# A change to a kernel

A Trainium2 kernel in raw Bass. Each change is traced through the code before it is run; then its result is given, and at the end why.

## The inputs

From the reference program:

~~~python
D_MODEL = 1024
BATCH = 1
SEQ = 256
DEPTH = 2
PLE_DIM = 256
MLA_HEADS = 8
MLA_NOPE = 64
MLA_ROPE = 32
MLA_V = 64
MLA_QK = MLA_NOPE + MLA_ROPE
MLA_Q_LORA = 384
MLA_KV_LORA = 128
ROPE_THETA = 10000.0
Q_BLOCK = 128
FNET_GROUPS = 4
GQA_Q_HEADS = 8
GQA_KV_HEADS = 2
GQA_GROUP = GQA_Q_HEADS // GQA_KV_HEADS
GQA_HEAD_DIM = 64
WINDOW = 128
WIN_BLOCK = 128
FFN_DIM = -(-8 * D_MODEL // (3 * 256)) * 256
RMS_EPS = 1e-6
IN_SPLITS = (MLA_Q_LORA, MLA_KV_LORA, MLA_ROPE,
             GQA_Q_HEADS * GQA_HEAD_DIM, GQA_KV_HEADS * GQA_HEAD_DIM, GQA_KV_HEADS * GQA_HEAD_DIM,
             D_MODEL, D_MODEL, D_MODEL)
IN_COLS = sum(IN_SPLITS)
N_HEADS = 16
HEAD_DIM = 64
ATTN_DIM = N_HEADS * HEAD_DIM
ROT_DIM = HEAD_DIM // 4
ROPE_THETA_2 = 500000.0
D_FF = 2816
FFN_RESIDUAL_WEIGHT = 0.5
N_A_LAYERS = DEPTH // 2
N_B_LAYERS = DEPTH - N_A_LAYERS
DILATION_PAIRS = ((128, 1), (512, 4), (2048, 16))
MOBA_BLOCK = 256
MOBA_TOPK = 3
MOBA_Q_CHUNK = 32
def setup_inputs(seed=0):
    out = dict(first_inputs(seed))
    for name, value in second_inputs(seed + 1).items():
        if name != "x":
            out[name + "_2"] = value
    return out
def setup_inputs(seed=0):
    import zlib
    import numpy as np
    out = dict(_drawn_inputs(seed))
    spreads = {}
    factors = {'mla_q_norm': 3.635,
     'gqa_sink': 5.743,
     'ffn1_norm_2': 8.0,
     'mix_norm_2': 8.0,
     'ffn2_norm_2': 8.0,
     'kv_norm_2': 8.0,
     'final_norm_2': 2.727}
    for name, (base, spread) in spreads.items():
        noise = np.random.default_rng([zlib.crc32(name.encode()), seed]).standard_normal(out[name].shape)
        drawn = base * np.exp(spread * noise) if base else spread * noise
        out[name] = __import__('jax').numpy.asarray(drawn.astype(out[name].dtype))
    for name, factor in factors.items():
        out[name] = (out[name] * factor).astype(out[name].dtype)
    return out
~~~

## The kernel

This version passes the check below. Parts that the changes do not touch are left out, as marked.

~~~python
import math
from collections import namedtuple
from contextlib import ExitStack
import numpy as np
import concourse.bass as bass
from concourse import mybir
P = 128
S = 256
T = S // P
D = 1024
DT = D // P
DEPTH = 2
# ... lines 13 to 29 left out
CH = 256
NCH = FFN // CH
# ... lines 32 to 34 left out
SLOTS = 3
# ... lines 36 to 59 left out
TURN1 = runs(("v", 4), ("v", 2), ("a", 2), ("v", 2), ("av", 4), ("a", 16), ("v", 2),
             ("v", 4), ("v", 4), ("v", 2), ("a", 2), ("v", 4))
TN_MIX, TN_C, TN_QC, TN_KC, TN_Q, TN_K, TN_HEAD, TN_P, TN_MERGE, TN_FFN, TN_HID, TN_PLE = (
    0, 4, 6, 8, 10, 14, 18, 34, 36, 40, 44, 48)
TURNS_FFN = 2 * T
TURN_FFN2 = (("v", 4 + T), ("a", T))
TURN2 = runs(*TURN_FFN2, ("v", 4), ("a", 4), ("v", 4), ("a", 16), *TURN_FFN2, ("v", 4),
             *TURN_FFN2, ("v", 4), ("v", 4), ("a", 4), ("a", 16), *TURN_FFN2)
TURN_HI1 = runs(("1", 6), ("0", 28), ("1", 12), ("0", 2), ("1", 4))
HI_FFN2 = (("1", 4 + T), ("0", T))
TURN_HI2 = runs(*HI_FFN2, ("1", 4), ("0", 24), *HI_FFN2, ("1", 4), *HI_FFN2, ("1", 4), ("0", 24), *HI_FFN2)
assert len(TURN_HI1) == len(TURN1) and len(TURN_HI2) == len(TURN2)
SCORE1 = runs(("a", H1), ("v", H1))
SCORE2 = runs(("v", 2 * H2))
CLASSES = {
    "half": (HALF1, HALF2),
    "turn": (TURN1, TURN2),
    "score": (SCORE1, SCORE2),
    "gu": ("v" * (2 * NCH), "v" * (2 * NCH * 4)),
    "pair": ("v" * H1, "v" * H2),
}
PROBS = 3
WARM_SHORT, WARM_LONG, WARM_START = 6, 3, 18
AHEAD_ONE, AHEAD_TWO = 6, 3
BASE = 1
BY_DMA = ("landed", "gain_in", "aux_in")
PER_LAYER = dict(
    landed=32 * UNITS1 // SLOTS, hi=UNITS1, lo=UNITS1,
    half_done=len(HALF1), turn_done=len(TURN1), score_done=2 * H1, gu_done=2 * NCH, pair_done=H1,
    half_hi=3 * FGROUPS, mirror_hi=FGROUPS, mirror_lo=FGROUPS, turn_hi=TURN_HI1.count("1"), pair_hi=H1,
    squared=14, inverse=14, gain_in=48, aux_in=32, silu=T + NCH,
    hidden_hi=NCH, hidden_lo=NCH, times=2 * NCH, low_half=2 * NCH, last_sum=CH // P, spread=T,
    h_ready=6, c_ready=2, x_ready=6, e_ready=2, merged=2,
    q_ready=1, k_ready=1, kc_ready=1, shift=2 * H1, expd=H1, probs=2 * H1, alibi=H1,
    v_link=39, g_link=16, trig=1,
)
for _c, (_one, _) in CLASSES.items():
    for _e in SPIN:
        PER_LAYER[f"{_c}_read_{_e}"] = _one.count(_e)
PER_CHUNK = dict(landed=32, hi=3, lo=3, used=2, gu_done=2, gu_read_v=2, silu=1, hidden_hi=1, hidden_lo=1,
                 times=2, low_half=2)
def unit_ends():
    used = 0
    def plain(n):
        nonlocal used
        out = [("used", used + i + 1) for i in range(n)]
        used += n
        return out
    def wide(units, hf):
        return [*plain(units - 1), ("half_done", hf + 2)]
# ... lines 110 to 116 stand in the diff
        one += [*plain(1), ("half_done", HF_Z + 2 * c + 2)]
    one += [("half_done", HF_UQ + 2), ("half_done", HF_UQ + 4), ("half_done", HF_UKV + 2)]
    one += [("half_done", HF_F + 3 * FGROUPS)]
    for c in range(4):
        one += [*plain(1), ("half_done", HF_GB + 2 * c + 2)]
    for units, hf in ((4, HF_GA), (2, HF_BA), (4, HF_GC), (2, HF_BC),
                      (4, HF_OUT), (1, HF_PROJ)):
        one += wide(units, hf)
    one += ffn(0, HF_DOWN) + wide(4, HF_PG)
    assert len(one) == UNITS1
    per_layer, used = used, 0
    def values(hf):
        return [*wide(2, hf), *wide(2, hf + 2)]
    two = ffn(0, 0) + wide(4, 2) + wide(4, 4) + values(6) + wide(4, 10)
    two += ffn(2 * NCH, 12) + wide(4, 14) + ffn(4 * NCH, 16)
    two += wide(4, 18) + values(20) + wide(4, 24) + ffn(6 * NCH, 26)
    return one, two, per_layer
ENDS1, ENDS2, PER_LAYER["used"] = unit_ends()
class Ready:
    def __init__(self, before=None, amid=None, rest=None, seam=False, rows_first=False):
        self.before = before or (lambda t, kt: None)
        self.amid = amid or (lambda t, kt: None)
        self.rest = rest or (lambda t, kt: None)
        self.seam = seam
        self.rows_first = rows_first
AT_ONCE = Ready()
Head = namedtuple("Head", "score_bank score turn output_bank output")
class Place:
    def __init__(self):
        self.layer = None
        self.chunk = None
    def at(self, name, n):
        key = {"landed": "landed", "gain_in": "gain_in"}.get(name.rstrip("0123456789"), name)
        per = PER_LAYER[key]
        if self.layer is None:
            v = DEPTH * per + n
        elif n >= 0:
            v = self.layer * per + n
        else:
            assert DEPTH == 2
            v = self.layer * (per + n)
        if self.chunk is not None:
            v = v + self.chunk * PER_CHUNK[key]
        return v if key in BY_DMA else v + BASE
    def read(self, cls, k):
        one, two = CLASSES[cls]
        if self.layer is None and k >= 0:
            return two[k], f"{cls}_read_{two[k]}", two[: k + 1].count(two[k])
        if k >= 0:
            return one[k], f"{cls}_read_{one[k]}", one[: k + 1].count(one[k])
        e = one[len(one) + k]
        return e, f"{cls}_read_{e}", one[: len(one) + k + 1].count(e) - one.count(e)
    def end_of(self, u):
        if self.layer is None and u >= 0:
            return ENDS2[u]
        if u >= UNITS1:
            name, n = ENDS1[u - UNITS1]
            assert ENDS1[u - UNITS1] == ENDS2[u - UNITS1]
            return name, n + PER_LAYER[name]
        if u >= 0:
            return ENDS1[u]
        name, n = ENDS1[UNITS1 + u]
        return name, n - PER_LAYER[name]
def two_blocks(nc, A, out):
    ctx = ExitStack()
    with ctx:
# ... lines 183 to 187 left out
        raw = sb("raw", [P, SLOTS, UW])
        whi = sb("whi", [P, SLOTS, UW], F32R)
        wlo = sb("wlo", [P, SLOTS, UW], F32R)
# ... lines 191 to 195 left out
        hid = sb("hid", [P, T, CH])
        hid_hi = sb("hid_hi", [P, CH // P, S], F32R)
        hid_lo = sb("hid_lo", [P, CH // P, S], F32R)
        prob = sb("prob", [P, PROBS, T, S])
        tail = under("tail", [P, 2, CH // P, S], F32R)
# ... lines 201 to 266 left out
        def scale_places(w):
            flat = q2[:, 0, :] if w.layer is None else dist_at
            return (flat[:, 0:S], flat[:, S:2 * S].rearrange("p (t n) -> p t n", t=T),
                    flat[:, 2 * S:4 * S].rearrange("p (j n) -> p j n", j=CH // P))
        sems = {}
        def sem(name):
            if name not in sems:
                sems[name] = ctx.enter_context(nc.semaphore(name))
            return sems[name]
        counted = [sem(name) for name in PER_LAYER if name not in BY_DMA]
        landed = [sem(f"landed{s}") for s in range(SLOTS)]
        s_in = {n: sem(f"in_{n}") for n in ("x0", "x1", "gain", "pos", "const", "mask", "out", "out_r")}
        s_setup = sem("setup")
        s_setup_g = sem("setup_g")
        s_parts = sem("parts")
        s_ident = sem("ident_ready")
        s_first_hi = sem("first_hi")
        s_end_left = sem("end_left")
        s_end_added = sem("end_added")
        s_end_squared = sem("end_squared")
        s_end_gained = sem("end_gained")
        s_end_result = sem("end_result")
        blk = ctx.enter_context(nc.Block())
        def u_view(buf, u, kts, cols):
            return buf[:, u % SLOTS, 0:kts * cols].rearrange("p (k n) -> p k n", k=kts)
        def unit_words(u):
            if u < U_UQ:
                c = u // 2
                return 4 * (Z_CUTS[c + 1] - Z_CUTS[c])
            if u < U_UKV:
                return 3 * (H1 * QK // 2)
            return {U_UKV: 1024, U_DFT: 2 * 3 * FCOLS}.get(u, UW)
        @blk.sync
        def _(sp):
            w = Place()
            def load(u, parts):
                sp.wait_ge(sem("lo"), w.at("lo", u - SLOTS + 1))
                assert len(parts) == 2
                for dst, src in parts:
                    sp.dma_start(dst, src).then_inc(landed[u % SLOTS], 16)
            def block(name, li, k0, kts, n0, cols):
                src = A[name][bass.ds(li, 1), k0 * P:(k0 + kts) * P, n0:n0 + cols]
                return src.rearrange("a (k p) n -> p (a k) n", p=P)
            def wide(u, name, li, k0, n0=0):
                v = u_view(raw, u, 2, D)
                load(u, [(v[:, k:k + 1, :], block(name, li, k0 + k, 1, n0, D)) for k in range(2)])
            def ffn_units(u, names, li):
                wg, wu, wd = names
                def gu(u, k0, n0):
                    v = raw[:, u % SLOTS, :].rearrange("p (k g n) -> p k g n", k=4, g=2)
                    parts = []
                    for g, name in enumerate((wg, wu)):
                        src = A[name][bass.ds(li, 1), k0 * P:(k0 + 4) * P, bass.ds(n0, CH)]
                        parts.append((v[:, :, g, :], src.rearrange("a (k p) n -> p (a k) n", p=P)))
                    load(u, parts)
                def down(u, row0):
                    v = u_view(raw, u, 2, D)
                    parts = []
                    for k in range(2):
                        src = A[wd][bass.ds(li, 1), bass.ds(row0 + k * P, P), :]
                        parts.append((v[:, k, :], src.rearrange("a p n -> p (a n)")))
                    load(u, parts)
                gu(u, 0, 0)
                gu(u + 1, 4, 0)
# ... lines 331 to 338 stand in the diff
                gu(last + 1, 4, (NCH - 1) * CH)
                down(last + 2, (NCH - 2) * CH)
                down(last + 3, (NCH - 1) * CH)
            sp.dma_start(xs[:, 0, :], A["x"][0, 0:P, :]).then_inc(s_in["x0"], 16)
            with sp.Fori(0, DEPTH) as li:
                w.layer = li
                for c in range(3):
                    n0, cols = Z_CUTS[c], Z_CUTS[c + 1] - Z_CUTS[c]
                    for j in range(2):
                        v = u_view(raw, 2 * c + j, 4, cols)
                        load(2 * c + j, [(v[:, k:k + 2, :], block("w_in", li, 4 * j + k, 2, n0, cols)) for k in (0, 2)])
                for j in range(2):
                    cols = H1 * QK // 2
                    v = u_view(raw, U_UQ + j, 3, cols)
                    load(U_UQ + j, [(v[:, 0:2, :], block("w_uq", li, 0, 2, j * cols, cols)),
                                    (v[:, 2:3, :], block("w_uq", li, 2, 1, j * cols, cols))])
                v = u_view(raw, U_UKV, 1, D)
                load(U_UKV, [(v[:, :, n:n + 512], block("w_ukv", li, 0, 1, n, 512)) for n in (0, 512)])
                v = u_view(raw, U_DFT, 2, 3 * FCOLS)
                load(U_DFT, [(v[:, k, :], A["dft"][k * P:(k + 1) * P, :]) for k in range(2)])
                for u0, name, first in ((U_GATE_B, "w_in", Z_SMALL + D), (U_BR_B, "w_branch_b", 0)):
                    for u in range(4):
                        v = u_view(raw, u0 + u, 4, D // 2)
                        load(u0 + u, [(v[:, k:k + 2, :], block(name, li, 4 * (u % 2) + k, 2,
                                                              first + u // 2 * (D // 2), D // 2))
                                      for k in (0, 2)])
                for u0, g0, br, name, tiles in ((U_GATE_A, 0, U_BR_A, "w_branch_a", 4),
                                                (U_GATE_C, 2, U_BR_C, "w_branch_c", 4)):
                    for j in range(4):
                        wide(u0 + j, "w_in", li, 2 * j, Z_SMALL + g0 * D)
                    for j in range(tiles // 2):
                        wide(br + j, name, li, 2 * j)
                for j in range(4):
                    wide(U_OUT + j, "w_out", li, 2 * j)
                wide(U_PROJ, "w_ple_proj", li, 0)
                ffn_units(U_FFN, ("w_ffn_gate", "w_ffn_up", "w_ffn_down"), li)
                for j in range(4):
                    wide(U_PGATE + j, "w_ple_gate", li, 2 * j)
            w.layer = None
            u = 0
            ffn1 = ("ffn1_w_gate_2", "ffn1_w_up_2", "ffn1_w_down_2")
            ffn2 = ("ffn2_w_gate_2", "ffn2_w_up_2", "ffn2_w_down_2")
            ffn_units(u, ffn1, 0)
            u += UNITS_FFN
            for n in range(2):
                for j in range(4):
                    wide(u + j, "a_w_qkv_2", 0, 2 * j, n * D)
                u += 4
            for i in range(4):
                v = u_view(raw, u + i, 4, D // 2)
                load(u + i, [(v[:, k:k + 2, :], block("a_w_qkv_2", 0, 4 * (i % 2) + k, 2,
# ... lines 390 to 421 left out
        def _(pe):
# ... lines 423 to 524 left out
            def ffn(u, gu, tn, hf, ready, between=None, by_columns=False):
                def gate_up(u, gu, ready=None):
                    def tile(t, units=range(2)):
# ... lines 528 to 537 left out
                        if 1 in units:
                            last.then_inc(sem("gu_done"), 1)
                    return tile
                def turn_hidden(n, tn, tiles=range(T)):
                    for t in tiles:
                        pe.wait_ge(sem("gu_read_v"), w.at("gu_read_v", n + t + 1))
                        turn(tn + t, lambda j: hid[:, t, j * P:(j + 1) * P], CH // P)
                def spread_scales(tn):
                    for t in range(T):
                        free_before("turn", tn + t)
                        pe.wait_ge(sem("spread"), w.at("spread", nth * T + t + 1))
                        nc.tensor.matmul(ps[:, 2 + (tn + t) % 2, 0:P], ones[:, :], diagonal[:, t, :],
                                         start=True, stop=True).then_inc(sem("turn_done"), 1)
                def columns(u, half, gu, between=None, by_columns=False):
                    unit_there(u)
                    at = (slice(None), u % SLOTS, slice(None))
                    vh, vl = (b[at].rearrange("p (k g n) -> p k g n", k=4, g=2) for b in (whi, wlo))
                    order = [(g, j) for g in range(2) for j in range(CH // P)]
                    if by_columns:
                        order.sort(key=lambda at: at[1])
                    for n, (g, j) in enumerate(order):
                        if half == 0 and between is None and j == 0:
                            free_before("gu", gu + g)
                        elif half == 0 and g == 0 and between is not None:
                            was_read("gu", gu - 2 + j)
                        elif half == 0 and j == 0 and between is not None:
                            between()
                        bank = ps[:, 2 * g + j, :]
                        cols = slice(j * P, (j + 1) * P)
                        for k in range(4):
                            kt = 4 * half + k
                            nc.tensor.matmul(bank.rearrange("p (a n) -> p a n", a=2), vh[:, k, g, cols], both[:, :, kt, :],
                                             start=half == 0 and k == 0, stop=False)
                            last = nc.tensor.matmul(bank[:, 0:S], vl[:, k, g, cols], act_hi[:, kt, :],
                                                    start=False, stop=half == 1 and k == 3)
                        if half == 1 and n % 2 == 1:
                            last.then_inc(sem("gu_done"), 1)
                    if half == 0:
                        last.then_inc(sem("used"), 1)
                def hidden_there(c):
                    pe.wait_ge(sem("hidden_lo"), w.at("hidden_lo", nth * NCH + c + c // (NCH - 1)))
                def down_by_columns(u, c):
                    hi, lo = tail[:, 0], tail[:, 1]
                    vh, vl = u_view(whi, u, 2, D), u_view(wlo, u, 2, D)
                    hidden_there(c)
                    for n, done in ((0, s_end_left), (1, sem("half_done"))):
                        cols = slice(n * 512, (n + 1) * 512)
                        product([([ps[:, 6 + n, :]], hi[:, k, P:S], lo[:, k, P:S],
                                  [vh[:, k, cols]], [vl[:, k, cols]]) for k in range(2)],
                                False, True).then_inc(done, 1)
                def down(u, c, tiles=range(T), stop=False, between=None):
                    unit_there(u)
                    hi, lo = (tail[:, 0], tail[:, 1]) if stop else (hid_hi, hid_lo)
                    vh, vl = u_view(whi, u, 2, D), u_view(wlo, u, 2, D)
                    if c != 0:
                        hidden_there(c)
                    for t in tiles:
                        if c == 0:
                            free_before("half", hf + t)
                            if w.layer is not None:
                                was_read("half", hf - 1)
                            was_read("turn", tn + t)
                        outs = [ps[:, 4 + 2 * t + n, :] for n in range(2)]
                        last = product([(outs, hi[:, k, t * P:(t + 1) * P], lo[:, k, t * P:(t + 1) * P],
                                         [vh[:, k, n * 512:(n + 1) * 512] for n in range(2)],
                                         [vl[:, k, n * 512:(n + 1) * 512] for n in range(2)]) for k in range(2)],
                                       c == 0, stop, rows_lo=between)
                        if stop:
                            last.then_inc(sem("half_done"), 1)
                    if not stop and t == T - 1:
                        last.then_inc(sem("used"), 1)
                nth = gu // (2 * NCH)
                _, diagonal, _ = scale_places(w)
                tile = gate_up(u, gu, ready)
                tile(0)
                tile(1)
                def first_hidden():
                    turn_hidden(gu, tn)
                    spread_scales(tn + T)
# ... lines 617 to 629 stand in the diff
                columns(u + 1, 1, gu, by_columns=True)
                down(u + 2, NCH - 2, tiles=(0,))
                down(u + 3, NCH - 1, tiles=(0,), stop=True)
                down(u + 2, NCH - 2, tiles=(1,))
                if by_columns:
                    down_by_columns(u + 3, NCH - 1)
                else:
                    down(u + 3, NCH - 1, tiles=(1,), stop=True, between=between)
            def head(i, sc, tn, q, k, v, causal):
                def score_bank():
                    free_before("score", sc)
                    if not causal and i == 4:
                        was_read("turn", TN_K + 2)
                        was_read("turn", TN_K + 3)
                def score(t):
                    cols = (t + 1) * P if causal else S
                    return nc.tensor.matmul(ps[:, sc % 2, t * S:t * S + cols], q[t], k[:, 0:cols],
                                            start=True, stop=True)
                def turn_probs():
                    if causal:
                        was_read("turn", tn - 1)
                    else:
                        free_before("turn", tn)
                    bank = 2 if causal else 2 + tn % 2
                    pe.wait_ge(sem("probs"), w.at("probs", sc + 1))
                    for kt in range(T):
                        for t in range(kt if causal else 0, T):
                            last = nc.tensor.transpose(ps[:, bank, kt * S + t * P:kt * S + (t + 1) * P],
                                                       prob[:, sc % PROBS, t, kt * P:(kt + 1) * P], ident[:, :])
                    last.then_inc(sem("turn_done"), 1)
                pair, odd = sc // 2, sc % 2
                def output_bank():
                    if not odd and not causal:
                        free_before("pair", pair)
                    if not odd and causal and pair % (H2 // 2):
                        was_read("pair", pair - 1)
                    was_read("turn", tn)
                def output(kt):
                    c0 = kt * P if causal else 0
                    o = ps[VD * odd:VD * (odd + 1), 3 if causal else 5 + 2 * (pair % 2), c0:S]
                    return nc.tensor.matmul(o, v[:, kt], probT[:, sc % 2, kt, c0:S],
                                            start=kt == 0, stop=kt == T - 1)
                return Head(score_bank, score, turn_probs, output_bank, output)
            def scores(*pair):
                for one in pair:
                    one.score_bank()
                for t in range(T):
                    for one in pair:
                        last = one.score(t)
                        if t == T - 1:
# ... lines 680 to 1039 left out
        def _(act):
            w = Place()
            done = [0]
            def split(n):
                for _ in range(n):
                    u = done[0]
                    if w.layer is None and u == len(ENDS2):
                        return
                    act.wait_ge(landed[u % SLOTS], w.at(f"landed{u % SLOTS}", 32 * (u // SLOTS + 1)))
                    if not at_start:
                        name, k = w.end_of(u - SLOTS)
                        act.wait_ge(sem(name), w.at(name, k))
                    words = unit_words(u) if w.layer is not None else UW
                    nc.scalar.activation(whi[:, u % SLOTS, 0:words], raw[:, u % SLOTS, 0:words], ACT.Copy)\
                        .then_inc(sem("hi"), 1)
                    done[0] += 1
# ... lines 1056 to 1058 left out
                                     ACT.Copy).then_inc(sem("turn_hi"), 1)
            def turned_copy(k, dst, n=4, rows=P, bank=None):
                act.wait_ge(sem("turn_done"), w.at("turn_done", k + 1))
                bank = 2 + k % 2 if bank is None else bank
                nc.scalar.activation(dst, ps[0:rows, bank, 0:n * P].rearrange("p (j c) -> p j c", j=n),
                                     ACT.Copy).then_inc(sem("turn_read_a"), 1)
            def turned_rows_hi(k, tiles=range(T), dst=act_hi):
                for t in tiles:
                    for g in range(2):
                        turned_hi(k + 2 * t + g, dst[:, 4 * g:4 * g + 4, t * P:(t + 1) * P])
            def half_there(hf):
                act.wait_ge(sem("half_done"), w.at("half_done", hf + 1))
            def half_bank(hf, banks=1):
                return ps[:, 4 + 2 * (hf % 2):4 + 2 * (hf % 2) + banks, :].rearrange("p b n -> p (b n)")
            def square(n, src, scale=None):
                words = src.shape[-1]
                act.wait_ge(sem("squared"), w.at("squared", n))
                nc.scalar.activation(junk[:, 0:words], src, ACT.Square, scale=scale or float(words) ** -0.5,
                                     accum_out=stat[:, stat_of(w, n), 0:1])\
                    .then_inc(sem("squared"), 1)
            def inverse_there(n):
                act.wait_ge(sem("inverse"), w.at("inverse", n + 1))
            def ffn(gu, tn, norm, between=None):
                def silu(t):
                    act.wait_ge(sem("gu_done"), w.at("gu_done", gu + t + 1))
                    nc.scalar.activation(hid[:, t, :], ps[:, t, 0:CH], ACT.Silu, scale=scale_of(w, norm + t))\
                        .then_inc(sem("silu"), 1)
                nth = gu // (2 * NCH)
                scale_row, _, up_sum = scale_places(w)
                def columns_silu(n, dst=hid[:, :, :]):
                    act.wait_ge(sem("times"), w.at("times", nth * 2 * NCH + n))
                    nc.scalar.activation(dst, dst, ACT.Silu).then_inc(sem("silu"), 1)
                def columns_hi(n, src=hid[:, :, :], dst=hid_hi[:, :, :]):
                    act.wait_ge(sem("times"), w.at("times", nth * 2 * NCH + n))
                    nc.scalar.activation(dst, src, ACT.Copy).then_inc(sem("hidden_hi"), 1)
                def low_half(n, dst, g, js=slice(0, CH // P)):
                    act.wait_ge(sem("gu_done"), w.at("gu_done", gu + n))
                    nc.scalar.activation(dst[:, js, :], ps[:, 2 * g:2 * g + 2, S:2 * S][:, js, :], ACT.Copy)\
                        .then_inc(sem("low_half"), 1)
                inverse_there(norm)
                silu(0)
                if between is None:
                    split(1)
                else:
                    between()
                inverse_there(norm + 1)
                silu(1)
                split(1)
                for t in range(T):
                    turned_hi(tn + t, hid_hi[:, :, t * P:(t + 1) * P], CH // P)
                for t in range(T):
# ... lines 1110 to 1119 stand in the diff
                done[0] += 3 * (NCH - 3)
                split(1)
                act.wait_ge(sem("hidden_lo"), w.at("hidden_lo", nth * NCH + NCH - 2))
                for j in range(CH // P):
                    js = slice(j, j + 1)
                    low_half(2 * NCH - 1 + j, hid, 0, js)
                    low_half(2 * NCH - 1 + j, up_sum, 1, js)
                    columns_silu(2 * (NCH - 2) + 2 * j + 1, hid[:, j, :])
                    columns_hi(2 * (NCH - 2) + 2 * j + 2, hid[:, j, :], tail[:, 0, j, :])
                split(1)
            def exps(i, scale=None, sink_h=None, causal=False):
                _, nm, sm, _, es = soft_of(i)
                if causal:
                    _, name, k = w.read("score", i)
                    act.wait_ge(sem(name), w.at(name, k))
                else:
                    act.wait_ge(sem("shift"), w.at("shift", i + 1))
                if sink_h is not None:
                    nc.scalar.activation(es, nm, ACT.Exp, bias=sink[:, sink_h:sink_h + 1])
                for t in range(T):
                    cols = (t + 1) * P if causal else S
                    src = prob[:, i % PROBS, t, 0:cols] if scale is None else ps[:, i % 2, t * S:t * S + cols]
                    last = nc.scalar.activation(prob[:, i % PROBS, t, 0:cols], src, ACT.Exp, bias=nm[:, t:t + 1],
                                                scale=scale or (-1.0 if causal else 1.0),
                                                accum_out=sm[:, t:t + 1])
                last.then_inc(sem("expd" if scale is None else "score_read_a"), 1)
            def probs_turned(sc, tn, causal):
                act.wait_ge(sem("turn_done"), w.at("turn_done", tn + 1))
                bank = ps[:, 2 if causal else 2 + tn % 2, :].rearrange("p (k n) -> p k n", k=T)
                if causal:
                    nc.scalar.activation(probT[:, sc % 2, 0, :], bank[:, 0, :], ACT.Copy)
                    nc.scalar.activation(probT[:, sc % 2, 1, P:S], bank[:, 1, P:S], ACT.Copy)\
                        .then_inc(sem("turn_read_a"), 1)
                else:
                    nc.scalar.activation(probT[:, sc % 2, :, :], bank, ACT.Copy).then_inc(sem("turn_read_a"), 1)
            def pair_hi(pair, dst):
                act.wait_ge(sem("pair_done"), w.at("pair_done", pair + 1))
                src = ps[:, 3 if w.layer is None else 5 + 2 * (pair % 2), 0:S]
                nc.scalar.activation(dst, src, ACT.Copy).then_inc(sem("pair_hi"), 1)
            def square_second():
                act.wait_ge(sem("x_ready"), w.at("x_ready", 0))
                square(1, xs[:, 1, :])
            def layer1():
                square_second()
                for t in range(T):
                    act.wait_ge(sem("half_read_v"), w.at("half_read_v", HF_Z + t + 1))
                    square(2 + 2 * t, zs[:, t, 0:Q_LORA])
                    square(3 + 2 * t, zs[:, t, Q_LORA:LORA])
                split(1)
                act.wait_ge(s_setup, ANGLE_STEPS)
# ... lines 1170 to 1327 left out
            def first_split(u):
# ... lines 1329 to 1331 left out
                done[0] += 1
# ... lines 1333 to 1340 left out
            with act.Fori(0, DEPTH) as li:
                w.layer = li
                done[0] = SLOTS + 1
                layer1()
                assert done[0] == UNITS1 + SLOTS + 1, done
            w.layer = None
            done[0] = SLOTS + 1
# ... lines 1348 to 1459 left out
        def _(dve):
            w = Place()
            done = [0]
# ... lines 1463 to 1467 left out
            def split(n):
                for _ in range(n):
                    u = done[0]
                    if w.layer is None and u == len(ENDS2):
                        return
                    dve.wait_ge(sem("hi"), w.at("hi", u + 1))
                    words = unit_words(u) if w.layer is not None else UW
                    nc.vector.tensor_tensor(wlo[:, u % SLOTS, 0:words], raw[:, u % SLOTS, 0:words],
                                            whi[:, u % SLOTS, 0:words].bitcast(F32), ALU.subtract)\
                        .then_inc(sem("lo"), 1)
                    done[0] += 1
# ... lines 1479 to 1511 left out
            def ffn(gu, tn, norm, share, first=None, then=None):
                nth = gu // (2 * NCH)
# ... lines 1514 to 1519 left out
                def silu_there(n):
                    dve.wait_ge(sem("silu"), w.at("silu", nth * (T + NCH) + n))
                def times_up(t):
                    silu_there(t + 1)
                    nc.vector.tensor_tensor(hid[:, t, :], ps[:, t, CH:2 * CH], hid[:, t, :], ALU.mult)\
                        .then_inc(sem("gu_read_v"), 1)
                def sum_parts(dst, g, js=slice(0, CH // P)):
                    return nc.vector.tensor_tensor(dst, ps[:, 2 * g:2 * g + 2, 0:S][:, js, :], dst, ALU.add)
                def low_there(n):
                    dve.wait_ge(sem("low_half"), w.at("low_half", nth * 2 * NCH + n))
                def was_summed(n):
                    dve.wait_ge(sem("gu_read_v"), w.at("gu_read_v", gu + n))
                def times_scale(js=slice(0, CH // P)):
                    here = hid[:, js, :]
                    rows = scale_row.unsqueeze(1).to_broadcast(list(here.shape))
                    nc.vector.tensor_tensor(here, here, rows, ALU.mult).then_inc(sem("times"), 1)
                def times_silu(n, js=slice(0, CH // P)):
                    silu_there(n)
                    nc.vector.tensor_tensor(hid[:, js, :], up_sum[:, js, :], hid[:, js, :], ALU.mult)                        .then_inc(sem("times"), 1)
                def columns(c):
                    low_there(2 * c - 1)
                    sum_parts(hid[:, :, :], 0).then_inc(sem("gu_read_v"), 1)
                    was_summed(2 * c + 1)
                    times_scale()
                    low_there(2 * c)
                    sum_parts(up_sum, 1).then_inc(sem("gu_read_v"), 1)
                    was_summed(2 * c + 2)
                    times_silu(T + c)
                def hidden_lo(n, src=hid[:, :, :], lo=hid_lo[:, :, :], hi=hid_hi[:, :, :]):
                    dve.wait_ge(sem("hidden_hi"), w.at("hidden_hi", nth * NCH + n))
                    rest(lo, src, hi).then_inc(sem("hidden_lo"), 1)
                def last_columns(c, j):
                    js = slice(j, j + 1)
                    low_there(2 * c - 1 + 2 * j)
                    sum_parts(hid[:, js, :], 0, js).then_inc(sem("last_sum"), 1)
                    low_there(2 * c + 2 * j)
                    sum_parts(up_sum[:, js, :], 1, js).then_inc(sem("gu_read_v"), 1)
                    dve.wait_ge(sem("last_sum"), w.at("last_sum", nth * (CH // P) + j + 1))
                    times_scale(js)
                    was_summed(2 * c + 1 + j)
                    times_silu(T + c + j, js)
                    hidden_lo(c + j, hid[:, j, :], tail[:, 1, j, :], tail[:, 0, j, :])
                spread_scale(0)
                times_up(0)
                split(1)
                spread_scale(1)
                times_up(1)
                split(1)
                for t in range(T):
                    at = (slice(None), slice(None), slice(t * P, (t + 1) * P))
                    turned_lo(tn + t, hid_lo[at], hid_hi[at], CH // P)
                _, name, k = w.read("turn", tn + 2 * T - 1)
                dve.wait_ge(sem(name), w.at(name, k))
# ... lines 1573 to 1580 stand in the diff
                done[0] += 3 * (NCH - 3)
                for j in range(CH // P):
                    last_columns(NCH - 1, j)
                if first is not None:
                    first()
                if then is None:
                    split(1)
                else:
                    then()
            def shifts(i, add=None, scale=1.0, sink_h=None, causal=False):
                mx, nm, _, _, _ = soft_of(i)
                dve.wait_ge(sem("score_done"), w.at("score_done", i + 1))
                if add is None:
                    link(nc.vector.tensor_reduce(mx, ps[:, i % 2, :].rearrange("p (t n) -> p t n", t=T),
                                                 AX.X, ALU.max))
                    nc.vector.tensor_scalar(nm, mx, -scale, None, ALU.mult).then_inc(sem("shift"), 1)
                    return
                if i >= PROBS:
                    dve.wait_ge(sem("turn_done"), w.at("turn_done", turn_of(i - PROBS) + 1))
                nc.vector.memset(nm if sink_h is not None else mx, 0.0)
                if sink_h is None:
                    for t in range(T):
                        cols = (t + 1) * P if causal else S
                        last = nc.vector.tensor_tensor_reduce(
                            out=prob[:, i % PROBS, t, 0:cols], in0=ps[:, i % 2, t * S:t * S + cols],
                            in1=add[:, t, 0:cols], scale=-scale, scalar=3e38, op0=ALU.add, op1=ALU.min,
                            accum_out=nm[:, t:t + 1])
                    last.then_inc(sem("score_read_v"), 1)
                    return
                for t in range(T):
                    cols = (t + 1) * P if causal else S
                    last = nc.vector.tensor_tensor_reduce(
                        out=prob[:, i % PROBS, t, 0:cols], in0=ps[:, i % 2, t * S:t * S + cols],
                        in1=add[:, t, 0:cols], scale=scale, scalar=-3e38, op0=ALU.add, op1=ALU.max,
                        accum_out=mx[:, t:t + 1])
                last.then_inc(sem("score_read_v"), 1)
                _, name, n = w.read("score", i)
                dve.wait_ge(sem(name), w.at(name, n))
                nc.vector.tensor_scalar(nm, mx, sink[:, sink_h:sink_h + 1], -1.0, ALU.max, ALU.mult)\
                    .then_inc(sem("shift"), 1)
            def normalise(i, ready, with_sink=False, causal=False):
                _, _, sm, rs, es = soft_of(i)
                dve.wait_ge(sem(ready[0]), w.at(*ready))
                if with_sink:
                    link(nc.vector.tensor_tensor(sm, sm, es, ALU.add))
                link(nc.vector.reciprocal(rs, sm))
                for t in range(T):
                    cols = (t + 1) * P if causal else S
                    last = nc.vector.tensor_scalar(prob[:, i % PROBS, t, 0:cols], prob[:, i % PROBS, t, 0:cols],
                                                   rs[:, t:t + 1], None, ALU.mult)
                last.then_inc(sem("probs"), 1)
# ... lines 1632 to 1849 left out
            for u in range(2):
# ... lines 1851 to 1856 left out
                done[0] += 1
# ... lines 1858 to 1886 left out
            with dve.Fori(0, DEPTH) as li:
                w.layer = li
                done[0], links[0], hi_n[0] = SLOTS, 0, 2 * T
                layer1()
                assert done[0] == UNITS1 + SLOTS, done
# ... lines 1892 to 1894 left out
            done[0], links[0], hi_n[0] = SLOTS, 0, 2 * T
# ... lines 1896 to 2249 left out
~~~

## The check

Each version is built for the chip and then run in the instruction-level simulator with its race detector on. The run must end, and the outputs must be finite and agree with the reference within bounds. A version can fail by a data race, a semaphore race, a deadlock, NaN or inf, wrong values, a read of memory that it has not written, or a refusal by the build. The simulator fills memory that was never written with NaN and refuses most reads of bytes that still belong to an earlier tile.

## Change 1, to the kernel above

~~~diff
--- before.py
+++ after.py
@@ -110,7 +110,7 @@
     def ffn(gu, hf):
         out = [*plain(1), ("gu_done", gu + 2)]
         for c in range(1, NCH - 1):
-            out += [*plain(2), ("gu_done", gu + 2 * c + 2)]
+            out += [*plain(1), ("gu_done", gu + 2 * c + 2), *plain(1)]
         return [*out, *plain(1), ("gu_done", gu + 2 * NCH), *plain(1), ("half_done", hf + 2)]
     one = []
     for c in range(3):
@@ -331,8 +331,8 @@
                 with sp.Fori(0, NCH - 2) as i:
                     w.chunk = i
                     gu(u + 2, 0, i * CH + CH)
-                    down(u + 3, i * CH)
-                    gu(u + 4, 4, i * CH + CH)
+                    gu(u + 3, 4, i * CH + CH)
+                    down(u + 4, i * CH)
                 w.chunk = None
                 last = u + UNITS_FFN - 4
                 gu(last, 0, (NCH - 1) * CH)
@@ -617,13 +617,13 @@
                     for t in range(T):
                         was_read("turn", tn + T + t)
                 columns(u + 2, 0, gu + 2, first_hidden)
-                down(u + 3, 0)
-                columns(u + 4, 1, gu + 2)
+                columns(u + 3, 1, gu + 2)
+                down(u + 4, 0)
                 with pe.Fori(0, NCH - 3) as i:
                     w.chunk = i
                     columns(u + 5, 0, gu + 4)
-                    down(u + 6, 1)
-                    columns(u + 7, 1, gu + 4)
+                    columns(u + 6, 1, gu + 4)
+                    down(u + 7, 1)
                 w.chunk = None
                 u, gu = u + UNITS_FFN - 4, gu + 2 * (NCH - 1)
                 columns(u, 0, gu)
@@ -1110,10 +1110,14 @@
                     turned_copy(tn + T + t, scale_row[:, t * P:(t + 1) * P].unsqueeze(1), 1)
                 with act.Fori(0, NCH - 2) as i:
                     w.chunk = i
-                    split(2)
+                    split(1)
+                    act.wait_ge(sem("hidden_lo"), w.at("hidden_lo", nth * NCH))
                     low_half(3, hid, 0)
                     columns_silu(1)
                     low_half(4, up_sum, 1)
+                    split(1)
+                    name, k = w.end_of(done[0] - SLOTS)
+                    act.wait_ge(sem(name), w.at(name, k))
                     columns_hi(2)
                     split(1)
                 w.chunk = None
@@ -1573,8 +1577,8 @@
                 split(1)
                 with dve.Fori(0, NCH - 2) as i:
                     w.chunk = i
+                    columns(1)
                     split(1)
-                    columns(1)
                     hidden_lo(1)
                     split(2)
                 w.chunk = None
~~~

### Trace

1. Hunks in order.
 - `unit_ends.ffn`: per middle chunk the ends become used, `gu_done`, used.
 - Sync loop: the second gate/up half loads at `u+3` and the down rows at `u+4`, which alters `raw` slots and `landed`.
 - PE: `columns(...,1)` precedes `down`, in the peeled chunk and in the loop. This touches banks 0-3 and 4-7, `gu_done`, `used`, `hid_hi` and `hid_lo`.
 - ACT loop: `split(2)` is cut in two, and waits on `hidden_lo` and on `end_of(done[0] - SLOTS)` are added.
 - DVE loop: `columns(1)` moves ahead of `split(1)`.

2. Unit order. Let F be the first FFN unit and N = F+3·NCH.
 - Sync gives F+2 = half 0, F+3 = half 1, F+4 = down(0), then F+5, F+6 and F+7 for the next chunk. PE reads `u+2`, `u+3`, `u+4`, then `u+5`, `u+6`, `u+7`: the same kinds.
 - The last sync trip i = NCH-3 ends at N-5, and the tail starts at N-4 = `u + UNITS_FFN - 4`. The PE loop has NCH-3 trips from F+5 and also ends at N-5.
 - Each view fits its unit's layout.

3. End counts. PE increments `used` in tile F, in `columns(F+2,0)` and in `down(F+4)`; `columns(F+3,1)` increments only `gu_done`, twice. The table gives used 1, `gu_done` gu+2, used 2, `gu_done` gu+4, used 3. `PER_CHUNK` adds 2 and 2 per trip, which matches. The total per FFN is unchanged, so later entries hold.

4. Which unit is ACT at when its loop starts?
 - Layer 2 restarts at `done[0] = SLOTS + 1` = 4 with F = 0. The `split(1)` after `silu(1)` cannot be F+5: that would wait for `used` of `columns(F+2,0)`, while PE is inside it in `first_hidden`, waiting for later ACT copies. So the loop starts at F+5 at most.
 - F+5 fits both 4+1 there (with a `between` that splits nothing) and the tail, where N-1 is split before the last columns and N after.
 - The callers' other splits are left out, so the exact entry of each FFN is inferred from the printed lines.
 - DVE restarts at 3 and splits three times before its loop: F+3, F+4, F+5. It enters at F+6.

5. First trip, i = 0.
 - ACT splits F+5 after end F+2. DVE's split of F+5 before its loop can proceed.
 - PE `columns(F+3,1)` needs lo of F+3, which exists, and gives `gu_done` gu+3 and gu+4.
 - ACT does `low_half(3, hid, 0)`, and DVE sums and gives times 1. ACT does `columns_silu(1)` and then `low_half(4, up_sum, 1)`. DVE sums the up half and gives times 2.
 - ACT splits F+6 after end F+3 = `gu_done` gu+4, already reached. With `done[0]` = F+7 it then waits for end F+4, the `used` of `down(0)`. That down needs lo of F+4, made before the loops, and the turned hidden halves. Neither needs what ACT does next.
 - DVE splits F+6 after hi F+7, which ACT issued before this wait. No cycle here.

6. Does `columns_hi` overwrite `hid_hi` while down still reads it? Formerly `gu_done` of half 1 followed down on PE. Now it does not. The new lines `name, k = w.end_of(done[0] - SLOTS)` and `act.wait_ge(...)` wait for a `used` on down's last matmul. The Trainium skill's TensorE page states that matmuls start and complete in program order, so all reads are over. DVE's `hidden_lo(1)` waits on `hidden_hi`, which follows, so `hid_lo` is covered too.

7. Does `low_half(3, hid, 0)` overwrite `hid` while DVE's previous `hidden_lo` reads it? The old cover was the second unit of `split(2)`, which waited for down. The new wait is `w.at("hidden_lo", nth * NCH)` plus the chunk: 0 extra at i = 0, 1 at i = 1, NCH-3 at the last trip. Each equals the count of earlier loop trips of this FFN. The base nth·NCH matches NCH-2 loop increments plus 2 tail ones. At i = 0 the readers of `hid` were the PE transposes, whose `turn_done` ACT awaited in `turned_hi`. `up_sum` was last read by `times_silu`, whose count `columns_hi(2)` awaited one trip earlier.

8. Middle trip, i = 1.
 - DVE ends trip 0 with F+7 and F+8. F+7 needs ACT's split after `columns_hi`, whose end F+4 is met. F+8 needs ACT's first split of trip 1, waiting for `used` of `columns(F+5,0)`.
 - PE there needs lo of F+5 and `gu_read_v` from trip 0. Both exist.
 - Could ACT's `hidden_lo` wait block DVE? DVE issues `hidden_lo(1)` before its `split(2)`, and ACT splits F+8 before the wait.
 - PE `columns(F+6,1)` needs lo of F+6, split after DVE's `columns(1)`, which needed only gu+3 and gu+4. PE `down(F+7,1)` then needs `hidden_lo` 1 and lo of F+7. Everything advances.

9. Buffers by slot. Writing `whi` for F+6 replaces F+3, after both of its products (gu+4) and after DVE's lo of F+3, which PE had awaited. `wlo` of F+6 is written after hi of F+6 and so inherits that. `raw` of F+6 is loaded after lo of F+3. F+7 replaces F+4 after its `used`. `landed` still gains 32 per slot per chunk.

10. PSUM. Down now writes banks 4-7 while ACT and DVE read banks 0-3: different banks. ACT's read of banks 0-1 after gu+3 overlaps PE writes only in banks 2-3. The next half 0 waits in `free_before("gu", ...)` for sums that follow ACT's low-half reads. Its body is left out and the hunk does not alter it.

11. Last trip and tail. ACT leaves with `done[0]` = N-1 and its split waits for `used` of N-4. DVE's last split in the loop waits for that one. PE `columns(N-4,0)` needs lo of N-4, split at the end of the previous trip, and the sums of chunk NCH-2. ACT's printed wait for NCH-2 `hidden_lo` protects `hid`, and the tail hidden halves go to `tail`, so `down(u+2, NCH-2)` keeps reading intact `hid_hi`. The aliasing behind `tail` is left out, but the last loop trip has already awaited the down of chunk NCH-3.

12. Semaphores and operands. `used` has PE as its only printed incrementer, and `hidden_lo` has DVE. The new waits are thresholds of the existing form, and both names have `PER_CHUNK` entries. No new operand or tile appears.

13. Weighing. No fault was found. The riskiest access is ACT's write of `hid_hi` against `down`, closed by the wait on `end_of(done[0] - SLOTS)`. The remaining doubt is the inferred ACT entry of F+5 at every call. The forecast is that the version passes.

Verdict before the run: it passes the check (chance of passing: 88 in 100).

### Result

The version passed the check. It also gave the right result on a Trainium2 chip.

## Why change 1 passed

A near version failed with a data race:

~~~text
RaceCondition: Single-core race (core 0)
WRITE(hid) without proper synchronization with prior op READ(hid) which is DVE instruction #271, but this WRITE is only synchronized with DVE instructions through #270.
Prior Instruction I-9357 : DVE TensorTensor wait:S[hidden_hi]>=R[DVE_tmp_9354] out=[dt.float32r@hid_lo_set:[[512, 128], [1, 512]]] in=[dt.float32@hid_set:[[512, 128], [1, 512]], dt.float32@hid_hi_set:[[512, 128], [1, 512]]] op=AluOpType.subtract  update:S[hidden_lo]++1
[cut]
~~~

From that version to this one:

~~~diff
--- before.py
+++ after.py
@@ -1112,4 +1112,5 @@
                     w.chunk = i
                     split(1)
+                    act.wait_ge(sem("hidden_lo"), w.at("hidden_lo", nth * NCH))
                     low_half(3, hid, 0)
                     columns_silu(1)
~~~

The riskiest place is the reuse of `hid` across trips. In the old order a middle chunk ran `down` before the second `columns`. The second unit of ACT's `split(2)` then waited for the `used` of that `down`, and `down`, for `c != 0`, calls `hidden_there(c)` before its matmuls. So `low_half(3, hid, 0)` came after DVE's previous `hidden_lo`.

The new order removes that chain. In trip 1, `split(1)` on F+8 waits, besides `landed`, only for the `used` of `columns(F+5,0)`, and the `times` counts cover only up to `times_silu`. The added `act.wait_ge(sem("hidden_lo"), w.at("hidden_lo", nth * NCH))` supplies the missing order. The chunk term adds 0, 1, ..., NCH-3, exactly the earlier trips.

The near version differs only by that line. Its message names the prior DVE subtract reading `hid` with `update:S[hidden_lo]++1`, #271, while the write is ordered only through #270. The writer is not named; it is likely `low_half(3, hid, 0)`.

The other side, `hid_hi` against the later `down`, is held by the wait on `w.end_of(done[0] - SLOTS)`: F+4 in the first trip. The deciding rule comes from the code and the message: an overwrite on another engine needs a wait that covers the last read. That `used` on the last matmul covers the earlier ones rests on the Trainium skill's TensorE page.

The trace in hindsight. The forecast was right. Step 7 decided it: it found the lost cover of `hid`, the old `split(2)` through `down`, and matched the new threshold to the trips. Step 6 closed `hid_hi` in the same way. Step 4 inferred ACT's entry at F+5, since the callers' other splits are left out. Step 10 relied on the body of `free_before`, and step 11 on the aliasing of `tail`, both left out. The pass in the simulator, and the right result on the chip, leave no sign of a fault from these three.

To carry over. When a consumer is moved behind another step on its engine, list every buffer that the old wait on its completion protected, including those covered only through the consumer's own waits. Here `hid_hi` and `hid` each needed a new wait, and the `hidden_lo` threshold had to equal the number of earlier trips.
